# Sample-cache compression: the PE/DVE handshake is split from whole pairs into per-bank halves, with a reordered accumulation schedule

A Trainium2 kernel in raw Bass, reviewed for correctness before it was run.

## The reference

~~~python
import jax, jax.numpy as jnp
from jax import lax
import numpy as np
D_MODEL = 1024
BATCH = 1
SEQ = 1024
DEPTH = 2
DEC_BATCH = 8
DEC_SEQ = 4
PAST_LEN = 2048
PAGE_SIZE = 128
N_EVEN = (DEPTH + 1) // 2
N_ODD = DEPTH // 2
W_CONV = D_MODEL // 2
CONV_WIDTH = 31
N_HEADS = 8
HEAD_DIM = 64
KV_HEADS = 2
GROUP = N_HEADS // KV_HEADS
W_ATTN = N_HEADS * HEAD_DIM
KV_W = 2 * KV_HEADS * HEAD_DIM
CMP_STRIDE = 16
CMP_BLOCK = 2 * CMP_STRIDE
SEL_BLOCK = 64
N_SEL = 16
WINDOW = 512
Q_BLOCK = 128
W_POOL = D_MODEL
POOL_WINDOWS = (2, 4, 8, 16)
N_POOL_GROUPS = 4
POOL_GROUP_W = W_POOL // N_POOL_GROUPS
POOL_MAX = 16
LN_EPS = 1e-5
NEG_INF = -1e30
SEL_FORCE = 1e9
DEEPNORM_ALPHA = (2 * DEPTH) ** 0.25
DEEPNORM_BETA = (8 * DEPTH) ** -0.25
EVEN_SPLITS = (W_CONV, W_CONV, W_CONV, W_ATTN, KV_W, KV_W, KV_W, 3 * N_HEADS, W_ATTN)
E_IN = 3 * W_CONV + 2 * W_ATTN + 3 * KV_W + 3 * N_HEADS
kernel_name = 'hybrid_conv_nsa_pool_decoder_step'
def layer_norm(x, g, b):
    xf = x.astype(jnp.float32)
    mu = xf.mean(-1, keepdims=True)
    var = jnp.square(xf - mu).mean(-1, keepdims=True)
    y = (xf - mu) * lax.rsqrt(var + LN_EPS) * g.astype(jnp.float32) + b.astype(jnp.float32)
    return y.astype(x.dtype)
def masked_softmax(s, mask):
    s = jnp.where(mask, s.astype(jnp.float32), NEG_INF)
    return jax.nn.softmax(s, axis=-1) * mask
def even_project(x, w_in):
    B, T, _ = x.shape
    h = jnp.einsum('btd,de->bte', x, w_in)
    offsets = np.cumsum(EVEN_SPLITS)[:-1].tolist()
    a_val, a_glu, a_gate, q, kv_c, kv_s, kv_w, g, b_gate = jnp.split(h, offsets, axis=-1)
    kv_shape = (B, T, 2, KV_HEADS, HEAD_DIM)
    u = a_val * jax.nn.sigmoid(a_glu)
    return (u, a_gate, q.reshape(B, T, N_HEADS, HEAD_DIM), kv_c.reshape(kv_shape),
            kv_s.reshape(kv_shape), kv_w.reshape(kv_shape), g.reshape(B, T, N_HEADS, 3), b_gate)
def conv_branch(u_ext, a_gate, conv_w, conv_b, ln_g, ln_b):
    y = lax.conv_general_dilated(u_ext, conv_w[:, None, :], (1,), 'VALID',
                                 dimension_numbers=('NWC', 'WIO', 'NWC'),
                                 feature_group_count=W_CONV) + conv_b
    return jax.nn.silu(layer_norm(y, ln_g, ln_b)) * jax.nn.silu(a_gate)
def compress_kv(kv, w_cmp):
    B, L = kv.shape[:2]
    n_ch = L // CMP_STRIDE
    ch = kv[:, :n_ch * CMP_STRIDE].reshape(B, n_ch, CMP_STRIDE, 2, KV_HEADS, HEAD_DIM)
    kc = (jnp.einsum('bnjchd,jchd->bnchd', ch[:, :-1], w_cmp[:CMP_STRIDE])
          + jnp.einsum('bnjchd,jchd->bnchd', ch[:, 1:], w_cmp[CMP_STRIDE:]))
    kc_end = jnp.arange(n_ch - 1) * CMP_STRIDE + (CMP_BLOCK - 1)
    return kc[:, :, 0], kc[:, :, 1], kc_end
def select_blocks(kv):
    B, L = kv.shape[:2]
    ns = -(-L // SEL_BLOCK)
    kv = jnp.pad(kv, ((0, 0), (0, ns * SEL_BLOCK - L), (0, 0), (0, 0), (0, 0)))
    kv = kv.reshape(B, ns, SEL_BLOCK, 2, KV_HEADS, HEAD_DIM).transpose(3, 0, 4, 1, 2, 5)
    return kv[0], kv[1]
def nsa_block(q, g, q_pos, kc, vc, kc_end, ks, vs, kw, vw, kw_pos):
    B, Q = q.shape[:2]
    qg = q.reshape(B, Q, KV_HEADS, GROUP, HEAD_DIM) * (HEAD_DIM ** -0.5)
    s_c = jnp.einsum('bqhgd,bnhd->bhgqn', qg, kc)
    p_c = masked_softmax(s_c, kc_end[None, :] <= q_pos[:, None])
    o_c = jnp.einsum('bhgqn,bnhd->bqhgd', p_c.astype(vc.dtype), vc)
    ns, nc = ks.shape[2], kc.shape[1]
    per = SEL_BLOCK // CMP_STRIDE
    p_grp = jnp.pad(p_c.sum(2), ((0, 0), (0, 0), (0, 0), (0, per * ns - nc)))
    score = p_grp.reshape(B, KV_HEADS, Q, ns, per)[..., :per - 1].sum(-1)
    blk = jnp.arange(ns)[None, :]
    cur = (q_pos // SEL_BLOCK)[:, None]
    forced = (blk == 0) | ((blk >= cur - 1) & (blk <= cur))
    score = jnp.where(forced, SEL_FORCE, jnp.where(blk <= cur, score, -SEL_FORCE))
    n_top = min(N_SEL, ns)
    _, idx = lax.top_k(score, n_top)
    bi = jnp.arange(B)[:, None, None, None]
    hi = jnp.arange(KV_HEADS)[None, :, None, None]
    n_keys = n_top * SEL_BLOCK
    k_sel = ks[bi, hi, idx].reshape(B, KV_HEADS, Q, n_keys, HEAD_DIM)
    v_sel = vs[bi, hi, idx].reshape(B, KV_HEADS, Q, n_keys, HEAD_DIM)
    pos_sel = (idx[..., None] * SEL_BLOCK + jnp.arange(SEL_BLOCK)).reshape(B, KV_HEADS, Q, n_keys)
    s_s = jnp.einsum('bqhgd,bhqnd->bhgqn', qg, k_sel)
    p_s = masked_softmax(s_s, (pos_sel <= q_pos[:, None])[:, :, None])
    o_s = jnp.einsum('bhgqn,bhqnd->bqhgd', p_s.astype(v_sel.dtype), v_sel)
    rel = q_pos[:, None] - kw_pos[None, :]
    s_w = jnp.einsum('bqhgd,bwhd->bhgqw', qg, kw)
    p_w = masked_softmax(s_w, (rel >= 0) & (rel < WINDOW) & (kw_pos[None, :] >= 0))
    o_w = jnp.einsum('bhgqw,bwhd->bqhgd', p_w.astype(vw.dtype), vw)
    gq = jax.nn.sigmoid(g.reshape(B, Q, KV_HEADS, GROUP, 3).astype(jnp.float32)).astype(q.dtype)
    o = gq[..., 0:1] * o_c + gq[..., 1:2] * o_s + gq[..., 2:3] * o_w
    return o.reshape(B, Q, W_ATTN)
def mixer_out(a_out, b_out, b_gate, w_out):
    h = jnp.concatenate([a_out, b_out * jax.nn.silu(b_gate)], axis=-1)
    return jnp.einsum('bte,ed->btd', h, w_out)
def even_prompt(x, w_in, w_cmp, conv_w, conv_b, ln_g, ln_b, w_out):
    B, T, _ = x.shape
    u, a_gate, q, kv_c, kv_s, kv_w, g, b_gate = even_project(x, w_in)
    u_ext = jnp.pad(u, ((0, 0), (CONV_WIDTH - 1, 0), (0, 0)))
    a_out = conv_branch(u_ext, a_gate, conv_w, conv_b, ln_g, ln_b)
    kc, vc, kc_end = compress_kv(kv_c, w_cmp)
    ks, vs = select_blocks(kv_s)
    kw_pad = jnp.pad(kv_w, ((0, 0), (WINDOW, 0), (0, 0), (0, 0), (0, 0)))
    n_qb = T // Q_BLOCK
    q_b = jnp.swapaxes(q.reshape(B, n_qb, Q_BLOCK, N_HEADS, HEAD_DIM), 0, 1)
    g_b = jnp.swapaxes(g.reshape(B, n_qb, Q_BLOCK, N_HEADS, 3), 0, 1)
    def query_block(args):
        i, q_i, g_i = args
        start = i * Q_BLOCK
        kw_i = lax.dynamic_slice_in_dim(kw_pad, start, WINDOW + Q_BLOCK, axis=1)
        q_pos = start + jnp.arange(Q_BLOCK)
        kw_pos = start - WINDOW + jnp.arange(WINDOW + Q_BLOCK)
        return nsa_block(q_i, g_i, q_pos, kc, vc, kc_end, ks, vs, kw_i[:, :, 0], kw_i[:, :, 1], kw_pos)
    b_out = lax.map(query_block, (jnp.arange(n_qb), q_b, g_b))
    b_out = jnp.swapaxes(b_out, 0, 1).reshape(B, T, W_ATTN)
    y = mixer_out(a_out, b_out, b_gate, w_out)
    return y, kv_c, kv_s, kv_w[:, -min(WINDOW, T):], u_ext[:, -(CONV_WIDTH - 1):]
def even_sample(x, cache_c, cache_s, win_buf, conv_buf, page_table, w_in, w_cmp, conv_w, conv_b, ln_g, ln_b, w_out):
    B, T, _ = x.shape
    past_len = page_table.shape[1] * cache_c.shape[1]
    u, a_gate, q, kv_c, kv_s, kv_w, g, b_gate = even_project(x, w_in)
    u_ext = jnp.concatenate([conv_buf.astype(u.dtype), u], axis=1)
    a_out = conv_branch(u_ext, a_gate, conv_w, conv_b, ln_g, ln_b)
    def paged_rows(cache, new):
        past = cache[page_table].reshape((B, past_len) + cache.shape[2:])
        return jnp.concatenate([past.astype(new.dtype), new], axis=1)
    kc, vc, kc_end = compress_kv(paged_rows(cache_c, kv_c), w_cmp)
    ks, vs = select_blocks(paged_rows(cache_s, kv_s))
    win_ext = jnp.concatenate([win_buf.astype(kv_w.dtype), kv_w], axis=1)
    w_len = win_ext.shape[1]
    q_pos = past_len + jnp.arange(T)
    kw_pos = past_len + T - w_len + jnp.arange(w_len)
    b_out = nsa_block(q, g, q_pos, kc, vc, kc_end, ks, vs, win_ext[:, :, 0], win_ext[:, :, 1], kw_pos)
    y = mixer_out(a_out, b_out, b_gate, w_out)
    return y, kv_c, kv_s, win_ext[:, -min(WINDOW, w_len):], u_ext[:, -(CONV_WIDTH - 1):]
def pool_mixer(x, buf, pos0, w_in, w_grp, scale, w_out):
    B, T, _ = x.shape
    v, gate = jnp.split(jnp.einsum('btd,de->bte', x, w_in), 2, axis=-1)
    P = POOL_MAX - 1
    ext = jnp.concatenate([buf.astype(v.dtype), v], axis=1)
    cs = jnp.pad(jnp.cumsum(ext.astype(jnp.float32), axis=1), ((0, 0), (1, 0), (0, 0)))
    pos = pos0 + jnp.arange(T)
    means = []
    for gi, w in enumerate(POOL_WINDOWS):
        c0, c1 = gi * POOL_GROUP_W, (gi + 1) * POOL_GROUP_W
        win_sum = cs[:, P + 1:P + 1 + T, c0:c1] - cs[:, P + 1 - w:P + 1 - w + T, c0:c1]
        cnt = jnp.minimum(pos + 1, w).astype(jnp.float32)[None, :, None]
        means.append(win_sum / cnt)
    mean = jnp.stack(means, axis=2)
    d = (mean - v.reshape(B, T, N_POOL_GROUPS, POOL_GROUP_W).astype(jnp.float32)).astype(v.dtype)
    mixed = jnp.einsum('btgc,gce->btge', d, w_grp).reshape(B, T, W_POOL) * scale
    y = jnp.einsum('bte,ed->btd', mixed * jax.nn.silu(gate), w_out)
    return y, ext[:, -P:]
def setup_inputs(seed: int = 0) -> dict:
    key = jax.random.key(seed)
    ks = jax.random.split(key, 24)
    n_pages = PAST_LEN // PAGE_SIZE
    n_phys = (DEC_BATCH * n_pages * 5) // 4
    win_buf = min(WINDOW, PAST_LEN)
    nrm = jax.random.normal
    f32 = jnp.float32
    page_table = jax.random.permutation(ks[0], n_phys)[:DEC_BATCH * n_pages].reshape(DEC_BATCH, n_pages).astype(jnp.int32)
    cache_shape = (N_EVEN, n_phys, PAGE_SIZE, 2, KV_HEADS, HEAD_DIM)
    return {
        'x_prompt': nrm(ks[1], (BATCH, SEQ, D_MODEL), f32),
        'x_sample': nrm(ks[2], (DEC_BATCH, DEC_SEQ, D_MODEL), f32),
        'cache_kv_cmp': nrm(ks[3], cache_shape, f32),
        'cache_kv_sel': nrm(ks[4], cache_shape, f32),
        'state_win_kv': nrm(ks[5], (N_EVEN, DEC_BATCH, win_buf, 2, KV_HEADS, HEAD_DIM), f32),
        'state_conv': 0.5 * nrm(ks[6], (N_EVEN, DEC_BATCH, CONV_WIDTH - 1, W_CONV), f32),
        'state_pool': nrm(ks[7], (N_ODD, DEC_BATCH, POOL_MAX - 1, W_POOL), f32),
        'page_table': page_table,
        'w_in_even': nrm(ks[8], (N_EVEN, D_MODEL, E_IN), f32) * D_MODEL ** -0.5,
        'w_cmp': (1.0 + 0.1 * nrm(ks[9], (N_EVEN, CMP_BLOCK, 2, KV_HEADS, HEAD_DIM), f32)) / CMP_BLOCK,
        'conv_w': nrm(ks[10], (N_EVEN, CONV_WIDTH, W_CONV), f32) * CONV_WIDTH ** -0.5,
        'conv_b': 0.02 * nrm(ks[11], (N_EVEN, W_CONV), f32),
        'conv_ln_g': 1.0 + 0.05 * nrm(ks[12], (N_EVEN, W_CONV), f32),
        'conv_ln_b': 0.02 * nrm(ks[13], (N_EVEN, W_CONV), f32),
        'w_out_even': nrm(ks[14], (N_EVEN, W_CONV + W_ATTN, D_MODEL), f32) * (W_CONV + W_ATTN) ** -0.5 * DEEPNORM_BETA,
        'w_in_odd': nrm(ks[15], (N_ODD, D_MODEL, 2 * W_POOL), f32) * D_MODEL ** -0.5,
        'w_pool_grp': nrm(ks[16], (N_ODD, N_POOL_GROUPS, POOL_GROUP_W, POOL_GROUP_W), f32) * POOL_GROUP_W ** -0.5,
        'pool_scale': 1.0 + 0.05 * nrm(ks[17], (N_ODD, W_POOL), f32),
        'w_out_odd': nrm(ks[18], (N_ODD, W_POOL, D_MODEL), f32) * W_POOL ** -0.5 * DEEPNORM_BETA,
        'ln_g': 1.0 + 0.05 * nrm(ks[19], (DEPTH, D_MODEL), f32),
        'ln_b': 0.02 * nrm(ks[20], (DEPTH, D_MODEL), f32),
    }
def reference(x_prompt, x_sample, cache_kv_cmp, cache_kv_sel, state_win_kv, state_conv, state_pool, page_table,
              w_in_even, w_cmp, conv_w, conv_b, conv_ln_g, conv_ln_b, w_out_even,
              w_in_odd, w_pool_grp, pool_scale, w_out_odd, ln_g, ln_b):
    xp, xs = x_prompt, x_sample
    past_len = page_table.shape[1] * cache_kv_cmp.shape[2]
    kvc_p, kvs_p, win_p, conv_p, pool_p = [], [], [], [], []
    kvc_s, kvs_s, win_s, conv_s, pool_s = [], [], [], [], []
    for layer in range(DEPTH):
        j = layer // 2
        if layer % 2 == 0:
            dp, a1, a2, a3, a4 = even_prompt(xp, w_in_even[j], w_cmp[j], conv_w[j], conv_b[j],
                                             conv_ln_g[j], conv_ln_b[j], w_out_even[j])
            ds, b1, b2, b3, b4 = even_sample(xs, cache_kv_cmp[j], cache_kv_sel[j], state_win_kv[j], state_conv[j],
                                             page_table, w_in_even[j], w_cmp[j], conv_w[j], conv_b[j],
                                             conv_ln_g[j], conv_ln_b[j], w_out_even[j])
            kvc_p.append(a1); kvs_p.append(a2); win_p.append(a3); conv_p.append(a4)
            kvc_s.append(b1); kvs_s.append(b2); win_s.append(b3); conv_s.append(b4)
        else:
            buf0 = jnp.zeros((xp.shape[0], POOL_MAX - 1, W_POOL), xp.dtype)
            dp, a5 = pool_mixer(xp, buf0, 0, w_in_odd[j], w_pool_grp[j], pool_scale[j], w_out_odd[j])
            ds, b5 = pool_mixer(xs, state_pool[j], past_len, w_in_odd[j], w_pool_grp[j], pool_scale[j], w_out_odd[j])
            pool_p.append(a5); pool_s.append(b5)
        xp = layer_norm(DEEPNORM_ALPHA * xp + dp, ln_g[layer], ln_b[layer])
        xs = layer_norm(DEEPNORM_ALPHA * xs + ds, ln_g[layer], ln_b[layer])
    return (xp, xs,
            jnp.stack(kvc_p), jnp.stack(kvs_p), jnp.stack(win_p), jnp.stack(conv_p), jnp.stack(pool_p),
            jnp.stack(kvc_s), jnp.stack(kvs_s), jnp.stack(win_s), jnp.stack(conv_s), jnp.stack(pool_s))
_drawn_inputs = setup_inputs
def setup_inputs(seed=0):
    import zlib
    import numpy as np
    out = dict(_drawn_inputs(seed))
    spreads = {}
    factors = {'cache_kv_cmp': 8.0,
     'cache_kv_sel': 8.0,
     'w_cmp': 8.0,
     'conv_b': 8.0,
     'conv_ln_g': 8.0,
     'conv_ln_b': 27.746,
     'pool_scale': 6.212}
    for name, (base, spread) in spreads.items():
        noise = np.random.default_rng([zlib.crc32(name.encode()), seed]).standard_normal(out[name].shape)
        drawn = base * np.exp(spread * noise) if base else spread * noise
        out[name] = __import__('jax').numpy.asarray(drawn.astype(out[name].dtype))
    for name, factor in factors.items():
        out[name] = (out[name] * factor).astype(out[name].dtype)
    return out
~~~

## The kernel before

This version passed the check below.

Parts that the change does not touch are left out, as marked.

~~~python
from contextlib import ExitStack
import numpy as np
import concourse.bass as bass
from concourse import mybir
F32 = mybir.dt.float32
F32R = mybir.dt.float32r
BF16 = mybir.dt.bfloat16
I32 = mybir.dt.int32
ALU = mybir.AluOpType
ACT = mybir.ActivationFunctionType
AX = mybir.AxisListType.X
P = 128
D = 1024
SEQ = 1024
DB, DS = 8, 4
NSAMP = DB * DS
T = SEQ + NSAMP
CH = T // 3
KT = D // P
NTT = SEQ // P + 1
WC = 512
CW = 31
HD = 64
GROUP = 4
PAST, PAGE = 2048, 128
NPG = PAST // PAGE
CSTR = 16
NCP = SEQ // CSTR - 1
NCS = (PAST + DS) // CSTR - 1
SELB = 64
NBLK = PAST // SELB
NFREE = NBLK - 2
NPICK = 16 - 3
WIN = 512
PMAX = 16
ALPHA = 4.0 ** 0.25
EPS = 1e-5
NEG = -1e30
SCALE = HD ** -0.5
O_VAL, O_GLU, O_AG, O_Q, O_KV, O_G, O_BG = 0, 512, 1024, 1536, 2048, 2816, 2840
E_IN = 3352
UW = CW - 1 + SEQ
US = CW - 1 + DS
VW = PMAX - 1 + SEQ
VS = PMAX - 1 + DS
NM = 26
M_KV, M_Q, M_AG, M_G, M_BG = 8, 14, 18, 22, 23
NPAIR = 32
PAIRS = (0, 5, 5, 5, 5, 3, 3, 3, 3)
LOW_DVE = (10, 25)
def width(m):
    return 24 if m == M_G else P
def tok(tt):
    return slice(tt * P, min(tt * P + P, T))
def ntok(tt):
    return min(P, T - tt * P)
def program(nc, x_prompt, x_sample, cache_kv_cmp, cache_kv_sel, state_win_kv, state_conv, state_pool, page_table,
            w_in_even, w_cmp, conv_w, conv_b, conv_ln_g, conv_ln_b, w_out_even, w_in_odd, w_pool_grp, pool_scale,
            w_out_odd, ln_g, ln_b, y_prompt, y_sample, o_kvc_p, o_kvs_p, o_win_p, o_conv_p, o_pool_p,
            o_kvc_s, o_kvs_s, o_win_s, o_conv_s, o_pool_s):
    ctx = ExitStack()
    with ctx:
        ctx.enter_context(nc.allow_non_contiguous_dma("small rows and relayouts"))
        base = (nc.sbuf_base + 31) // 32 * 32
        arena = ctx.enter_context(nc.sbuf_tensor("arena", [P, (206016 + 6368) // 4], F32))
        def at(name, shape, dt, off):
            return nc.alloc_sbuf_tensor_at(name, shape, dt, offset=base + off)
        def sems(*names):
            return [ctx.enter_context(nc.semaphore(n)) for n in names]
        dram = lambda name, shape, dt=F32: nc.dram_tensor(name, shape, dt, kind="Internal").ap()
        gate_dram = dram("sample_gates", [DB, 8, DS, 3])
        x1_dram = dram("layer0_out", [T, D])
        PS = ctx.enter_context(nc.psum_tensor("PS", [P, 8, 512], F32))
        XH = at("XH", [P, KT, T], F32R, 0)
        XL = at("XL", [P, KT, T], F32R, 33792)
        XHf, XLf = XH[:].bitcast(F32), XL[:].bitcast(F32)
        Q = at("Q", [P, 4, T], F32, 67584)
        BG = at("BG", [P, 4, T], F32, 84480)
        KV = at("KV", [P, 6, T], F32, 101376)
        U = at("U", [P, 4, UW + DB * US], F32, 126720)
        AG = [at(f"AG{i}", [P, T], F32, o) for i, o in enumerate((126720, 132032, 193632, 197856))]
        Y = at("Y", [P, 4, T], F32, 147936)
        WRAW = at("WRAW", [P, 2, KT, P], F32, 164832)
        WH = at("WH", [P, 2, KT, P], F32R, 173024)
        WL = at("WL", [P, 2, KT, P], F32R, 181216)
        SIG = at("SIG", [P, T], F32, 189408)
        CTMP = at("CTMP", [P, 2048], F32, 67584)
        ACC = at("ACC", [P, 2, DB, P], F32, 193632)
        AB = at("AB", [P, P], F32, 75776)
        XC = at("XC", [P, 2, 4, 1024], F32, 67584)
        XIN = [at(f"XIN{i}", [P, D], F32, o) for i, o in enumerate(
            [101376 + 4096 * i for i in range(3)] + [147936 + 4096 * i for i in range(4)] + [189408, 121344])]
        ROWS = at("ROWS", [34, 512], F32, 101376 + 12288)
        WCR = at("WCR", [32, 256], F32, 101376 + 14336)
        PSR = at("PSR", [8, P], F32, 101376 + 15360)
        STC = at("STC", [120, 2, 512], F32, 101376 + 15872)
        cur = [206528]
        def const(name, shape, dt=F32):
# ... lines 99 to 101 left out
            return t
        ident = const("ident", [P, P])
        mask_cmp = const("mask_cmp", [P, 120], BF16)
        meanm = const("meanm", [P, P])
        SM = const("SM", [P, 208])
        ULAST_AT = cur[0]
        ULAST = const("ULAST", [P, 4, 62])
        idxf = const("idxf", [P, 56])
        idx = const("idx", [P, 50], I32)
        GTOK_AT = cur[0]
        GTOK = const("GTOK", [P, NTT, 24])
        KCT = const("KCT", [P, 2, 64])
        STAT = const("STAT", [P, 48])
        EPSC = const("EPSC", [P, 1])
        assert cur[0] <= 206016 + 6368, cur[0]
        VC = at("VC", [64, P], F32, ULAST_AT)
        CWT = SM[:, 0:136].rearrange("p (i k) -> p i k", i=4)
        WCT = SM[:, 136:200].rearrange("p (x j) -> p x j", x=2)
        PSC = SM[:, 200:208]
# ... lines 121 to 124 left out
        s_xc = sems("s_xc0", "s_xc1")
        (s_cpt, s_cp, s_past, s_kcts, s_vcn) = sems("s_cpt", "s_cp", "s_past", "s_kcts", "s_vcn")
        (s_wh, s_wl, s_mm, s_ev, s_u, s_cv, s_conv) = sems(
            "s_wh", "s_wl", "s_mm", "s_ev", "s_u", "s_cv", "s_conv")
# ... lines 129 to 139 left out
        UROW = at("UROW", [32, 2, 512], F32, 202304)
        G = at("G", [24, T], F32, 97152)
        KVROW = at("KVROW", [P, SEQ // P, 512], F32, 84480)
        KWROW = at("KWROW", [P, 4, P], F32, 189408)
        SROW = at("SROW", [NSAMP, 512], F32, 191456)
        KCTS = at("KCTS", [P, DB, P], F32, 101376)
        VCN = at("VCN", [P, DB, P], F32, 105600)
        SMP = at("SMP", [P, 2, DS, DB], F32, GTOK_AT)
        NSQ = 5
        SQ = at("SQ", [P, NSQ, CH], F32, 136256)
        RSTD = at("RSTD", [P, 3, CH], F32, 136256 + NSQ * CH * 4)
        LN_BANK = ((6, 7, 6), (7, 6, 7))
        TM = at("TM", [P, NTT, 768], F32, 164832)
# ... lines 153 to 177 left out
        for m in range(NM + 1):
            cnt[m % 2] += 16 * len(mm_cols(m))
            raw_need[m] = cnt[m % 2]
        def flat(banks):
# ... lines 182 to 184 left out
        def sp_program(sp):
            sp.dma_start(ROWS[0:CW, :], conv_w[0]).then_inc(s_rows, 16)
            for r, v in enumerate((conv_b, conv_ln_g, conv_ln_b)):
                sp.dma_start(ROWS[CW + r:CW + r + 1, :], v).then_inc(s_rows, 16)
            sp.dma_start(WCR[:, :], w_cmp[0].rearrange("j x g d -> j (x g d)")).then_inc(s_rows, 16)
# ... lines 190 to 246 left out
        def pool_program(po):
# ... lines 248 to 252 left out
            for r in range(8):
                po.dma_start(idx[r::8, 0:8], page_table.rearrange("b n -> n b")).then_inc(s_pt, 16)
            link(po.memset(ident[:, :], 0.0))
            po.affine_select(out=ident[:, :], in_=ident[:, :], compare_op=ALU.not_equal, fill=1.0, base=0,
                             pattern=[[-1, P]], channel_multiplier=1).then_inc(s_const, 1)
            link(po.iota(idx[:, 48:49], pattern=[[0, 1]], base=0, channel_multiplier=1))
            po.memset(meanm[:, :], 1.0 / WC).then_inc(s_const, 1)
            link(po.memset(mask_cmp[:, :], 0.0))
            link(po.affine_select(out=mask_cmp[:, :], in_=mask_cmp[:, :], compare_op=ALU.is_ge, fill=NEG,
                                  base=CSTR * 56 - 2 * CSTR + 1, pattern=[[-CSTR, 120]], channel_multiplier=1))
            def gather(n):
                if n >= 2:
                    po.wait_ge(s_cpt, 4 * (n - 1))
                for b in range(4):
                    o = 8 + 8 * (n % 4) + 4 * (n // 4) + b
                    po.indirect_dma_start(out=XC[:, n % 2, b, :], out_offset=None, in_=cmp_quarters,
                                          in_offset=bass.IndirectOffsetOnAxis(ap=idx[:, o:o + 1], axis=0))\
                        .then_inc(s_xc[n % 2], 16)
            po.wait_ge(s_idx, 1)
            low(po, 0)
            po.wait_ge(s_xt, 12)
            gather(0)
            def glu(i):
                po.wait_ge(s_ev, 2 + 2 * i + 2)
                po.tensor_tensor(U[:, i, CW - 1:UW], U[:, i, CW - 1:UW], SIG[:, 0:SEQ], ALU.mult)
# ... lines 278 to 299 left out
        def act_program(act):
# ... lines 301 to 318 left out
            def evac(m):
                b0 = 3 * (m % 2)
                three = PS[:, b0:b0 + 3, 0:CH]
                act.wait_ge(s_mm, m + 1)
                if m < M_KV and m % 2 == 0:
                    i = m // 2
                    act.activation(U[:, i, CW - 1:CW - 1 + 2 * CH].rearrange("p (a c) -> p a c", a=2),
# ... lines 326 to 376 left out
            def past(a):
                act.wait_ge(s_past, a + 1)
                act.activation(VCN[0:NCS, 4 * a:4 * a + 4, :], PS[0:NCS, 7 - a, :].rearrange("p (b n) -> p b n", b=4), ACT.Copy)\
                    .then_inc(s_vcn, 1)
            for m in range(NM + 1):
# ... lines 382 to 391 left out
                elif m == 19:
                    act.activation(KCTS[:, :, :], ACC[:, 0, :, :], ACT.Copy).then_inc(s_kcts, 1)
                    past(0)
                    past(1)
# ... lines 396 to 427 left out
        def dve_program(v):
# ... lines 429 to 435 left out
            v.memset(EPSC[:, :], EPS)
            v.memset(ACC[:, :, :, NCS:P], 0.0)
            v.wait_ge(s_pt, 16 * 8)
            link(v.tensor_copy(idxf[:, 0:8], idx[:, 0:8]))
            v.wait_ge(s_pool, 2)
            link(v.tensor_scalar(idx[:, 49:50], idx[:, 48:49], 7, None, ALU.bitwise_and))
            link(v.tensor_copy(idxf[:, 9:10], idx[:, 49:50]))
            link(v.tensor_scalar(idxf[:, 10:11], idxf[:, 9:10], 4.0, None, ALU.mult))
            link(v.tensor_scalar(idxf[:, 16:24], idxf[:, 0:8], 32.0, idxf[:, 10:11], ALU.mult, ALU.add))
            for q in range(1, 4):
                v.tensor_scalar(idxf[:, 16 + 8 * q:24 + 8 * q], idxf[:, 16:24], float(q), None, ALU.add)
            link(v.tensor_scalar(idxf[:, 48:56], idxf[:, 0:8], 8.0, idxf[:, 9:10], ALU.mult, ALU.add))
            v.tensor_copy(idx[:, 8:48], idxf[:, 16:56]).then_inc(s_idx, 1)
            v.wait_ge(s_small, 1)
# ... lines 450 to 452 left out
                    n = 2 * tt + hf
                    v.wait_ge(s_xh, n + 1)
                    v.tensor_tensor(XL[:, 4 * hf:4 * hf + 4, tok(tt)],
                                    PS[:, 3 + 2 * (tt % 2) + hf, :].rearrange("p (k t) -> p k t", k=4)[:, :, 0:ntok(tt)],
                                    XHf[:, 4 * hf:4 * hf + 4, tok(tt)], ALU.subtract).then_inc(s_xl, 1)
            for a in range(2):
                v.wait_ge(s_small, 2 + a)
                for i in range(4):
                    ins = v.tensor_copy(samples(U[:, i, UW:])[:, 4 * a:4 * a + 4, 0:CW - 1],
                                        PS[:, 6 + a, 120 * i:120 * i + 120].rearrange("p (b t) -> p b t", b=4))
            ins.then_inc(s_stcu, 1)
            def compress(p):
                group, j = p // 16, p % 16
                v.wait_ge(s_cpt, p + 1)
                for w in range(2):
                    for x in range(2):
                        n = 4 * p + 2 * w + x
                        if n % 64 >= 2:
                            v.wait_ge(s_cp, n - 1)
                        acc = ACC[:, x, 4 * group:4 * group + 4, 0:NCS]
                        rows = PS[:, 6 + x, :].rearrange("p (b n) -> p b n", b=4)[:, :, w:w + NCS]
                        weight = WCT[:, x, 16 * w + j:16 * w + j + 1]
                        if j == 0 and w == 0:
                            ins = v.tensor_scalar(acc, rows, weight, None, ALU.mult)
                        else:
                            ins = v.scalar_tensor_tensor(acc, rows, weight, acc, ALU.mult, ALU.add)
                        ins.then_inc(s_cp, 1)
            def compress_prompt():
                v.wait_ge(s_ev, 2 + M_KV + 2)
                for x in range(2):
                    for w in range(2):
                        link(v.tensor_tensor(CTMP[:, 0:1024].rearrange("p (n j) -> p n j", j=CSTR),
                                             KV[:, x, 0:SEQ].rearrange("p (n j) -> p n j", j=CSTR),
                                             WCT[:, x, 16 * w:16 * w + 16].unsqueeze(1).to_broadcast([P, SEQ // CSTR, CSTR]),
                                             ALU.mult))
                        link(v.tensor_reduce(AB[:, 64 * w:64 * w + 64],
                                             CTMP[:, 0:1024].rearrange("p (n j) -> p n j", j=CSTR), AX, ALU.add))
                    v.tensor_tensor(KCT[:, x, 0:NCP], AB[:, 0:NCP], AB[:, 65:128], ALU.add).then_inc(s_kct, 1)
                    v.wait_ge(s_kct, x + 1)
            def conv_samples():
                flat_tmp = CTMP[:, 0:2 * DS * DB * CW]
                for a in range(2):
# ... lines 495 to 501 left out
                    link(v.tensor_reduce(SMP[:, :, :, :].rearrange("p i t b -> p (i t b)"),
                                         flat_tmp.rearrange("p (x k) -> p x k", k=CW), AX, ALU.add))
                    for il in range(2):
                        i = 2 * a + il
                        ins = v.tensor_scalar(Y[:, i, SEQ:T].rearrange("p (b t) -> p t b", t=DS), SMP[:, il, :, :],
                                              CWT[:, i, CW:CW + 1], None, ALU.add)
                    link(ins)
                v.sem_inc(s_cs, 1)
            TAPS = [(pair, t, i) for pair in range(2) for t in range(1, CW) for i in (2 * pair, 2 * pair + 1)]
            done = [0]
            def taps(n):
                for c in range(done[0], min(done[0] + n, len(TAPS))):
                    pair, t, i = TAPS[c]
                    src, dst = U[:, i, t:t + SEQ], Y[:, i, 0:SEQ]
                    if t == 1:
                        v.wait_ge(s_tap0, i + 1)
                    else:
                        v.wait_ge(s_cv, c - 1)
                    v.scalar_tensor_tensor(dst, src, CWT[:, i, t:t + 1], dst, ALU.mult, ALU.add).then_inc(s_cv, 1)
                    done[0] = c + 1
                    if done[0] % (2 * (CW - 1)) == 0:
                        v.wait_ge(s_cv, done[0])
                        v.sem_inc(s_conv, 2)
            def low_next(m):
                if LOW_DVE[0] <= m < LOW_DVE[1]:
                    v.wait_ge(s_wl, m)
                    low(v, m)
            for m in range(1, 9):
                for n in range(PAIRS[m]):
                    compress(sum(PAIRS[:m]) + n)
                    if m >= 5:
                        taps(1)
            for m in range(9, LOW_DVE[1] - 1):
                taps(1 if m in (10, 11) else 3)
                low_next(m + 1)
                if m == 10:
                    compress_prompt()
                elif m == 11:
                    v.wait_ge(s_u, 4)
                    conv_samples()
                else:
                    taps(5)
            taps(len(TAPS))
            for c in range(3):
                v.wait_ge(s_mean, c + 1)
# ... lines 547 to 560 left out
        def pe_program(pe):
            pe.wait_ge(s_const, 2)
            pe.wait_ge(s_rows, 16 * 6)
            for i in range(4):
                pe.transpose(PS[:, 7, 34 * i:34 * i + 34], ROWS[:, i * P:i * P + P], ident[0:34, 0:34])
            for x in range(2):
                pe.transpose(PS[:, 7, 136 + 32 * x:168 + 32 * x], WCR[:, x * P:x * P + P], ident[0:32, 0:32])
            pe.transpose(PS[:, 7, 200:208], PSR[:, :], ident[0:8, 0:8]).then_inc(s_small, 1)
            def turn_x(tt):
                n = ntok(tt)
                pe.wait_ge(s_xin[tt], 16)
                for hf in range(2):
                    if tt >= 2:
                        pe.wait_ge(s_xl, 2 * (tt - 2) + hf + 1)
                    for j in range(4):
                        ins = pe.transpose(PS[:, 3 + 2 * (tt % 2) + hf, j * P:j * P + n],
                                           XIN[tt][0:n, (4 * hf + j) * P:(4 * hf + j + 1) * P], ident[0:n, 0:n])
                    ins.then_inc(s_xt, 1)
            def compress(p):
                load, group, j = p // 4, p // 16, p % 4
                if p == 0:
                    pe.wait_ge(s_stcu, 1)
                else:
                    pe.wait_ge(s_cp, 4 * p)
                if j == 0:
                    pe.wait_ge(s_xc[load % 2], 64 * (load // 2 + 1))
                for x in range(2):
                    for b in range(4):
                        ins = pe.transpose(PS[:, 6 + x, b * P:b * P + P],
                                           XC[:, load % 2, b, 256 * j + P * x:256 * j + P * x + P], ident[:, :])
                ins.then_inc(s_cpt, 1)
            def block(m, kk, cs=range(3)):
                slot, mcols = m % 2, width(m)
                for n, (w, x) in enumerate(((WH, XH), (WH, XL), (WL, XH))):
                    for c in cs:
                        ins = pe.matmul(PS[0:mcols, 3 * slot + c, 0:CH], w[:, slot, kk, 0:mcols], x[:, kk, c * CH:(c + 1) * CH],
                                        start=(kk == 0 and n == 0), stop=(kk == KT - 1 and n == 2))
                return ins
            for c in range(3):
                for tt in range(3 * c, 3 * c + 3):
                    turn_x(tt)
                if c == 2:
                    pe.wait_ge(s_stc, 16)
                    pe.wait_ge(s_smalle, 1)
                    for a in range(2):
                        if a == 0:
                            pe.wait_ge(s_xl, 16)
                        for i in range(4):
                            ins = pe.transpose(PS[:, 6 + a, 120 * i:120 * i + 120], STC[:, a, i * P:i * P + P],
                                               ident[0:120, 0:120])
                        ins.then_inc(s_small, 1)
                pe.wait_ge(s_xl, 6 * c + 6)
                if c == 0:
                    pe.wait_ge(s_wl, 1)
                for kk in range(KT):
                    ins = block(0, kk, (c,))
            ins.then_inc(s_mm, 1)
            def mean(c):
# ... lines 619 to 626 left out
                    pe.wait_ge(s_yc, 2)
                elif c == 1:
                    pe.wait_ge(s_yc, 3)
                else:
                    pe.wait_ge(s_stdc, 1)
                for i in range(4):
                    pe.wait_ge(s_sq, 4 * c + i + 1)
                    pe.matmul(PS[:, LN_BANK[1][c], 0:CH], meanm[:, :], SQ[:, (4 * c + i) % NSQ, :], start=(i == 0),
                              stop=(i == 3)).then_inc(s_sqr, 1)
            def one(m, between=()):
                pe.wait_ge(s_wl, m + 1)
                pe.wait_ge(s_ev, m + 1)
                for kk in range(KT):
                    for n in range(PAIRS[m] if m < len(PAIRS) else 0):
                        if kk == n * KT // PAIRS[m]:
                            compress(sum(PAIRS[:m]) + n)
                    for k, f, c in between:
                        if k == kk:
                            f(c)
                    ins = block(m, kk)
                ins.then_inc(s_mm, 1)
            def turn_rows(n):
                if n >= 2:
                    pe.wait_ge(s_rowc, n - 1)
                for x in range(4):
                    if n < 8:
                        out, src = PS[:, 6 + n % 2, x * P:x * P + P], KV[:, x, tok(n)]
                    elif n == 8:
                        out, src = PS[:, 6, x * P:x * P + P], KV[:, 4, tok(4 + x)]
                    else:
                        out, src = PS[0:NSAMP, 7, x * P:x * P + P], KV[:, x, SEQ:T]
                    ins = pe.transpose(out, src, ident[:, :])
                ins.then_inc(s_rowt, 1)
            def turn_past(a):
                for b in range(4):
                    ins = pe.transpose(PS[0:NCS, 7 - a, b * P:b * P + P], ACC[:, 1, 4 * a + b, 0:NCS], ident[:, :])
                ins.then_inc(s_past, 1)
            for m in range(1, 15):
                one(m)
            pe.wait_ge(s_cp, 4 * NPAIR)
            pe.wait_ge(s_ev, 2 + M_Q)
            for m in range(14, 19):
# ... lines 669 to 679 left out
            for i in range(4):
                pe.transpose(PS[0:CW - 1, 6, i * P:i * P + P], ULAST[:, i, 0:CW - 1], ident[:, :])
                ins = pe.transpose(PS[0:NSAMP, 7, i * P:i * P + P], ULAST[:, i, CW - 1:], ident[:, :])
            ins.then_inc(s_ut, 1)
            one(21)
            pe.wait_ge(s_ue, 2)
            pe.wait_ge(s_kct, 2)
            pe.transpose(PS[0:NCP, 6, 0:P], KCT[:, 1, 0:NCP], ident[:, :]).then_inc(s_vct, 1)
            one(M_G)
            one(23)
            pe.wait_ge(s_ev, 2 + M_G + 1)
            for tt in range(NTT):
                n = ntok(tt)
                ins = pe.transpose(PS[0:n, 7, 24 * tt:24 * tt + 24], G[:, tok(tt)], ident[0:24, 0:24])
            ins.then_inc(s_gt, 1)
            pe.wait_ge(s_vc, 1)
# ... lines 696 to 703 left out
            for n in range(5):
                if n == 4:
                    pe.wait_ge(s_stdc, 3)
                    for j, x in enumerate((3, 4, 5)):
                        ins = pe.transpose(PS[0:NSAMP, 7, j * P:j * P + P], KV[:, x, SEQ:T], ident[:, :])
                else:
                    if n == 3:
                        pe.wait_ge(s_stdc, 2)
                    for t in range(2):
                        for a in range(2):
                            ins = pe.transpose(PS[:, 3 + n, (2 * t + a) * P:(2 * t + a) * P + P], KV[:, 3 + 2 * a, tok(2 * n + t)],
                                               ident[:, :])
                ins.then_inc(s_tmt, 1)
            pe_late(pe)
        (s_sc, s_nm, s_exp, s_rc, s_scl, s_tpt, s_pted, s_ptea, s_pv, s_om, s_oh, s_ol) = sems(
            "s_sc", "s_nm", "s_exp", "s_rc", "s_scl", "s_tpt", "s_pted", "s_ptea", "s_pv", "s_om", "s_oh", "s_ol")
        PRS = at("PRS", [P, GROUP, SEQ], F32, 16896)
        PRW = at("PRW", [P, GROUP, WIN + P], F32, 50688)
        PRC = at("PRC", [P, GROUP, 64], F32, 60928)
        PT = at("PT", [P, 2, 512], F32, 61952)
        MASKC = at("MASKC", [P, SEQ], BF16, 202976)
        MASKW = at("MASKW", [P, WIN + P], BF16, 205024)
        NMX, DEN, RCP = (STAT[:, 12 * i:12 * i + 12] for i in range(3))
        CMPB, SELBR, WINB = 0, 1, 2
        UNITS = [(qt, gp, br) for qt in range(SEQ // P) for gp in range(2) for br in (SELBR, WINB, CMPB)]
        NP = 2 * len(UNITS)
        NO = 2 * (SEQ // P)
        QBD = at("QBD", [P, DB, 32], F32, 122496)
        SE = at("SE", [P, 64], F32, 124320)
        GR = STAT[:, 36:42].rearrange("p (a c) -> p a c", a=2)
        TCOL = SE[:, 6:7]
# ... lines 735 to 737 left out
        EMX, ENM, EDN, ERC = (SE[:, 27 + 4 * i:31 + 4 * i] for i in range(4))
        TI = at("TI", [P, 8], I32, 124320 + 256)
        NEWM = at("NEWM", [P, 2, NSAMP], F32, 124608)
        PTN = at("PTN", [NSAMP, 2, 64], F32, 124864)
        LOW = at("LOW", [P, 8], F32, 125376)
        GSM = at("GSM", [P, P], F32, 192480)
        LT = at("LT", [P, NFREE, NFREE], F32, 114048)
        RG = at("RG", [P, NFREE, NFREE], F32, 192480)
        RE = at("RE", [P, NFREE, NFREE], F32, 196096)
        RING = at("RING", [P, 2, 4096], F32, 126720)
        KTS = at("KTS", [P, 2, 512], F32, 114048)
        SS = at("SS", [P, PAST + NSAMP], F32, 192480)
        SW = at("SW", [P, WIN + NSAMP], F32, 200800)
        PTS = at("PTS", [P, 16, 64], F32, 159488)
        PTW = at("PTW", [P, 4, 64], F32, 163584)
# ... lines 753 to 765 left out
        def nkeys(u):
            return NCP if UNITS[u][2] == CMPB else P * len(key_tiles(u))
        def banks_each(u):
            return -(-nkeys(u) // 512)
        def probs(u, x, k0, n):
            return {SELBR: PRS, WINB: PRW, CMPB: PRC}[UNITS[u][2]][:, x, k0:k0 + n]
        def mask_of(u):
            qt, _, br = UNITS[u]
            n = nkeys(u)
            if br == CMPB:
                return mask_cmp[:, 56 - 8 * qt:56 - 8 * qt + NCP]
            if br == WINB and qt >= 4:
                return MASKW[:, :]
            return MASKC[:, SEQ - n:SEQ]
        PV_PARTS = 4
        SAMPLE = [(("csc",), 6000, 1600), (("cmax",), 0, 0), (("cexp",), 0, 0), (("cnorm",), 0, 0),
                   (("gs",), 4000, 600), (("take", ("gs",)), 0, 0), (("pct",), 1500, 300), (("take", ("pct",)), 0, 0)]
        SAMPLE += [(("rank", a, n), 2000, 0) for a in range(2) for n in range(3)]
        for gi in range(4):
            for i in range(5):
                for b in (2 * gi, 2 * gi + 1):
                    first = i == 0 and b == 2 * gi
                    SAMPLE += [(("kt", b, i), (16000 if gi else 2000) if first else 1000, 600), (("take", ("kt", b, i)), 0, 0)]
                SAMPLE += [(("sc", gi, i), 1000, 700), (("take", ("sc", gi, i)), 0, 0)]
# ... lines 790 to 800 left out
        BANK7.insert(0, ("csc",))
        filled = {x: n + 1 for n, x in enumerate(BANK7)}
        def emptied(x):
            if x == ("csc",):
                return s_cex, 2
            return s_xe, filled[x] - (filled[x] > filled[("csc",)])
        ORDER = []
        turn_unit, unit_last_turn, scores_end = [], {}, {}
        todo = [(u, i) for u in range(len(UNITS)) for i in range(len(key_tiles(u)))]
        at_ns, pair, since, later, to_exp, to_rcp, scaled = 0, 0, 0, [], [], [], -1
        nxt_sample, sample_at = 0, SAMPLE[0][1]
        LAG = 5000
        FIRST_H = 4
        while pair < NP or todo or nxt_sample < len(SAMPLE):
            if pair == NP and not todo:
                at_ns = max(at_ns, sample_at)
            while nxt_sample < len(SAMPLE) and sample_at <= at_ns:
                x, _, cost = SAMPLE[nxt_sample]
                ORDER.append(x)
                at_ns += cost
                nxt_sample += 1
                if nxt_sample < len(SAMPLE):
                    sample_at = at_ns + SAMPLE[nxt_sample][1]
            if pair == NP and not todo:
                ORDER += later
                later = []
                continue
            u, i = todo[0] if todo else (len(UNITS), 0)
            slot_free = pair < NP and (pair // 2 < 3 or pair // 2 - 3 < u)
            ready = todo and scaled >= 2 * u + 1 and (at_ns - scores_end[u] >= LAG or not slot_free)
            exp_now, rcp_now, to_rcp, to_exp = to_exp, to_rcp, to_exp, []
            if ready and (since < 2 or not slot_free):
                ORDER.append(("T", len(turn_unit), u, i))
                turn_unit.append(u)
                unit_last_turn[u] = len(turn_unit) - 1
                todo.pop(0)
                at_ns += 1050
# ... lines 838 to 849 left out
            scaled = max([scaled] + rcp_now)
            if pair == NP and to_exp:
                ORDER += [("C", p) for p in to_rcp] + [("E", NP - 1), ("C", NP - 1)]
                scaled, to_exp, to_rcp = NP - 1, [], []
            ORDER += later
            later = [("O", u // 3)] if turned_branch else []
            if pair == NP and not todo:
                ORDER.append(("F",))
        ORDER += later
        for n, x in enumerate([("H", i) for i in range(4)] + [("gather", 0), ("prep",)]):
            ORDER.insert(FIRST_H + 2 * n, x)
        ORDER.insert(FIRST_H + 40, ("prep2",))
        NB = 4
# ... lines 863 to 882 left out
        def pe_attention(pe):
            pending = [None]
            def values(t, u, i):
                qt, gp, br = UNITS[u]
# ... lines 887 to 906 left out
            def sample(x):
# ... lines 908 to 985 left out
                elif x[0] == "ot":
                    bank7_free(x)
                    pe.transpose(PS[:, 7, 0:P], OS[:, x[1], :], ident[:, :]).then_inc(s_xf, 1)
            pe.wait_ge(s_ev, 2 + NM + 1)
            for ev in ORDER:
                if ev == ("S", 1):
                    values_copied(pe)
                if ev[0] == "S":
# ... lines 994 to 998 left out
                    for b in range(0, nk, 512):
                        w = min(512, nk - b)
                        for h in range(2):
                            hb, j = HD * h, 2 * p + h
                            if b == 0 and row_waits[j] >= 0:
                                pe.wait_ge(s_exp, row_waits[j] + 1)
                            keys = {SELBR: KV[hb:hb + HD, 2, :], WINB: KV[hb:hb + HD, 4, :], CMPB: KCT[hb:hb + HD, 0, :]}[br]
# ... lines 1006 to 1027 left out
        def evacuate_turn(eng, copy, t, u, sem):
# ... lines 1029 to 1031 left out
            rows = NCP if UNITS[u][2] == CMPB else P
            copy(PT[0:rows, t % 2, :], PS[0:rows, 4 + t % 2, :]).then_inc(sem, 1)
        def act_attention(act):
            copy = lambda o, i: act.activation(o, i, ACT.Copy)
# ... lines 1036 to 1044 left out
            def sample(x):
# ... lines 1046 to 1057 left out
                elif x[0] == "take" and x[1][0] in ("pct", "kt", "pt"):
                    x = x[1]
                    act.wait_ge(s_xf, filled[x] - len([y for y in BANK7[:filled[x]] if y[0] == "pv"]))
                    if x[0] == "pct":
                        ins = copy(PTC[:, :, :], PS[:, 7, 0:2 * P].rearrange("p (a r) -> p a r", a=2))
# ... lines 1063 to 1079 left out
        def dve_attention(v, link):
            def recip(p):
# ... lines 1082 to 1086 left out
                v.reciprocal(RCP[:, c:c + 2], d).then_inc(s_rc, 1)
            def lowest(out, in0, mask, acc):
                return v.tensor_tensor_reduce(out=out, in0=in0, in1=mask, scale=-SCALE, scalar=1e27, op0=ALU.add, op1=ALU.min,
                                              accum_out=acc)
            def sample(x):
                if x[0] == "cmax":
# ... lines 1093 to 1096 left out
                    link(ins)
                    v.tensor_scalar(ENM[:, 0:2], EMX[:, 0:2], -SCALE, None, ALU.mult).then_inc(s_cnm, 1)
                elif x[0] == "cnorm":
                    for a in range(2):
                        v.wait_ge(s_cex, a + 1)
                        link(v.reciprocal(ERC[:, a:a + 1], EDN[:, a:a + 1]))
                        v.tensor_scalar(PC[:, a, 0:NCS], PC[:, a, 0:NCS], ERC[:, a:a + 1], None, ALU.mult).then_inc(s_pcn, 1)
                elif x == ("take", ("gs",)):
                    v.wait_ge(s_gr, 32)
# ... lines 1106 to 1111 left out
                    for a in range(2):
                        v.tensor_scalar(PC[:, a, :], PC[:, a, :], GR[:, a, 0:1], None, ALU.mult).then_inc(s_pcg, 1)
                    v.wait_ge(s_pcg, 2)
                elif x[0] == "rank":
# ... lines 1116 to 1141 left out
                elif x[0] == "take" and x[1][0] in ("sc", "new", "pv", "ot"):
# ... lines 1143 to 1145 left out
                    if x[0] == "pv":
                        v.wait_ge(s_pvb, gi + 1)
                        v.tensor_copy(OS[r, a, :], PS[r, 7, 0:P]).then_inc(s_xe, 1)
                        return
                    v.wait_ge(s_xf, filled[x] - len([y for y in BANK7[:filled[x]] if y[0] == "pv"]))
                    if x[0] == "sc" and x[2] < 4:
                        i = x[2]
# ... lines 1153 to 1310 left out
        WOH = at("WOH", [P, KT, D], F32R, 67584)
        WOL = at("WOL", [P, KT, D], F32R, 101376)
        WOR = [at("WOR0", [P, 4, D], F32, 134144), at("WOR1", [P, 4, D], F32, 139520)]
        XR = [at("XR0", [P, 2, D], F32, 150528), at("XR1", [P, 2, D], F32, 155904)]
        R = [at("R0", [P, 3, D], F32, 134144), at("R1", [P, 3, D], F32, 139520)]
        GB = at("GB", [P, 2, D], F32, 189408)
        BST = at("BST", [P, 2, 16], F32, 197600)
        names = ("wor0", "wor1", "wor2", "wor3", "woh", "wol", "wod", "gb", "xr0", "xr1", "y", "res", "var", "std", "nrm", "aff", "xt",
                 "xh", "xl", "st0", "st1", "st2", "rq")
        OUT = dict(zip(names, sems(*[f"s_o_{n}" for n in names])))
        LEFT = dict(wor0=48, wor1=48, wor2=48, wor3=48, woh=KT, wol=KT // 2, gb=32, xr0=16 * 5, xr1=16 * 4, y=NTT, res=NTT, var=NTT, std=NTT,
# ... lines 1322 to 1331 left out
        RES_IN = (x_rows, x1_rows)
        RES_OUT = (x1_rows, y_rows)
        W_OUT = (w_out_even[0], w_out_odd[0])
# ... lines 1335 to 1418 left out
        def dve_out(v, link, layer):
# ... lines 1420 to 1427 left out
            for tt in range(NTT):
# ... lines 1429 to 1441 left out
                link(v.bn_aggr(st[:, 12:14], st[:, 0:12].rearrange("p (a c) -> p a c", a=2)))
                v.tensor_scalar(st[:, 14:15], st[:, 13:14], EPS, None, ALU.add).then_inc(s["var"], 1)
                if layer == 0 and tt >= 3:
                    low(tt - 3)
# ... lines 1446 to 1469 left out
        def pool_out(po, layer):
            s = OUT
            wait_out(po, layer, "gb", 32)
            for tt in range(NTT):
# ... lines 1474 to 1476 left out
                wait_out(po, layer, "rq", tt + 1)
                po.tensor_tensor(r, r, GB[0:ntok(tt), 1, :], ALU.add).then_inc(s["aff"], 1)
        V = at("V", [P, KT, VW + DB * VS], F32, 67584)
        GT = at("GT", [P, KT, T], F32, 105696)
        SA = at("SA", [P, VW + DB * VS], F32, 139488)
        SB = at("SB", [P, VW + DB * VS], F32, 144256)
        GRAW = at("GRAW", [P, 8, 256], F32, 149056)
        VLAST = at("VLAST", [P, KT, 47], F32, 157248)
        STP = at("STP", [120, D], F32, 197728)
        VROW = at("VROW", [NSAMP, 2, D], F32, 197728)
        GH = at("GH", [P, 8, 256], F32R, 173024)
        GL = at("GL", [P, 8, 256], F32R, 181216)
        RT = at("RT", [P, 16], F32, 158784)
        RTI = at("RTI", [P, 16], F32, 158848)
# ... lines 1491 to 1722 left out
_INS = ['x_prompt', 'x_sample', 'cache_kv_cmp', 'cache_kv_sel', 'state_win_kv', 'state_conv', 'state_pool', 'page_table',
        'w_in_even', 'w_cmp', 'conv_w', 'conv_b', 'conv_ln_g', 'conv_ln_b', 'w_out_even', 'w_in_odd', 'w_pool_grp',
        'pool_scale', 'w_out_odd', 'ln_g', 'ln_b']
_OUTS = [(1, SEQ, D), (DB, DS, D),
         (1, 1, SEQ, 2, 2, HD), (1, 1, SEQ, 2, 2, HD), (1, 1, WIN, 2, 2, HD), (1, 1, CW - 1, WC), (1, 1, PMAX - 1, D),
         (1, DB, DS, 2, 2, HD), (1, DB, DS, 2, 2, HD), (1, DB, WIN, 2, 2, HD), (1, DB, CW - 1, WC), (1, DB, PMAX - 1, D)]
def kernel(**inputs):
# ... lines 1730 to 1733 left out
    for name in _INS:
        a = np.ascontiguousarray(inputs[name])
        arrays["in_" + name] = a
        args.append(nc.dram_tensor("in_" + name, a.shape, mybir.dt.from_np(a.dtype), kind="ExternalInput").ap())
    for i, shape in enumerate(_OUTS):
        args.append(nc.dram_tensor(f"out_{i}", shape, F32, kind="ExternalOutput").ap())
# ... lines 1740 to 1743 left out
~~~

## The change

The compression of the paged cache turns XC on the PE into PSUM banks 6 and 7 and lets the DVE accumulate weighted rows into ACC. Previously the PE waited for all four DVE steps of a pair before it refilled both banks. The change hands over each bank on its own: the PE refills the K bank while the DVE still works on the V bank, using a shared schedule `CP_STEPS` and its positions `cp_after`. The transposes are also spread more finely between the matmul groups, so that neither engine waits long for the other.

~~~diff
--- before.py
+++ after.py
@@ -47,8 +47,10 @@
 M_KV, M_Q, M_AG, M_G, M_BG = 8, 14, 18, 22, 23
 NPAIR = 32
 PAIRS = (0, 5, 5, 5, 5, 3, 3, 3, 3)
 LOW_DVE = (10, 25)
+CP_STEPS = [x for p in range(NPAIR + 1) for x in ((p, 0, 0), (p - 1, 1, 1), (p, 0, 1), (p, 1, 0)) if 0 <= x[0] < NPAIR]
+cp_after = {x: n + 1 for n, x in enumerate(CP_STEPS)}
 def width(m):
     return 24 if m == M_G else P
 def tok(tt):
     return slice(tt * P, min(tt * P + P, T))
@@ -261,9 +263,9 @@
             link(po.affine_select(out=mask_cmp[:, :], in_=mask_cmp[:, :], compare_op=ALU.is_ge, fill=NEG,
                                   base=CSTR * 56 - 2 * CSTR + 1, pattern=[[-CSTR, 120]], channel_multiplier=1))
             def gather(n):
                 if n >= 2:
-                    po.wait_ge(s_cpt, 4 * (n - 1))
+                    po.wait_ge(s_cpt, 8 * (n - 1))
                 for b in range(4):
                     o = 8 + 8 * (n % 4) + 4 * (n // 4) + b
                     po.indirect_dma_start(out=XC[:, n % 2, b, :], out_offset=None, in_=cmp_quarters,
                                           in_offset=bass.IndirectOffsetOnAxis(ap=idx[:, o:o + 1], axis=0))\
@@ -461,23 +463,24 @@
                     ins = v.tensor_copy(samples(U[:, i, UW:])[:, 4 * a:4 * a + 4, 0:CW - 1],
                                         PS[:, 6 + a, 120 * i:120 * i + 120].rearrange("p (b t) -> p b t", b=4))
             ins.then_inc(s_stcu, 1)
             def compress(p):
+                for q, x, w in ((p, 0, 0), (p - 1, 1, 1), (p, 0, 1), (p, 1, 0)):
+                    if 0 <= q < NPAIR:
+                        compress_half(q, x, w)
+            def compress_half(p, x, w):
                 group, j = p // 16, p % 16
-                v.wait_ge(s_cpt, p + 1)
-                for w in range(2):
-                    for x in range(2):
-                        n = 4 * p + 2 * w + x
-                        if n % 64 >= 2:
-                            v.wait_ge(s_cp, n - 1)
-                        acc = ACC[:, x, 4 * group:4 * group + 4, 0:NCS]
-                        rows = PS[:, 6 + x, :].rearrange("p (b n) -> p b n", b=4)[:, :, w:w + NCS]
-                        weight = WCT[:, x, 16 * w + j:16 * w + j + 1]
-                        if j == 0 and w == 0:
-                            ins = v.tensor_scalar(acc, rows, weight, None, ALU.mult)
-                        else:
-                            ins = v.scalar_tensor_tensor(acc, rows, weight, acc, ALU.mult, ALU.add)
-                        ins.then_inc(s_cp, 1)
+                v.wait_ge(s_cpt, 2 * p + x + 1)
+                if cp_after[(p, x, w)] > 2:
+                    v.wait_ge(s_cp, cp_after[(p, x, w)] - 2)
+                acc = ACC[:, x, 4 * group:4 * group + 4, 0:NCS]
+                rows = PS[:, 6 + x, :].rearrange("p (b n) -> p b n", b=4)[:, :, w:w + NCS]
+                weight = WCT[:, x, 16 * w + j:16 * w + j + 1]
+                if j == 0 and w == 0:
+                    ins = v.tensor_scalar(acc, rows, weight, None, ALU.mult)
+                else:
+                    ins = v.scalar_tensor_tensor(acc, rows, weight, acc, ALU.mult, ALU.add)
+                ins.then_inc(s_cp, 1)
             def compress_prompt():
                 v.wait_ge(s_ev, 2 + M_KV + 2)
                 for x in range(2):
                     for w in range(2):
@@ -530,8 +533,9 @@
                 for n in range(PAIRS[m]):
                     compress(sum(PAIRS[:m]) + n)
                     if m >= 5:
                         taps(1)
+            compress(NPAIR)
             for m in range(9, LOW_DVE[1] - 1):
                 taps(1 if m in (10, 11) else 3)
                 low_next(m + 1)
                 if m == 10:
@@ -575,24 +579,26 @@
                     for j in range(4):
                         ins = pe.transpose(PS[:, 3 + 2 * (tt % 2) + hf, j * P:j * P + n],
                                            XIN[tt][0:n, (4 * hf + j) * P:(4 * hf + j + 1) * P], ident[0:n, 0:n])
                     ins.then_inc(s_xt, 1)
-            def compress(p):
-                load, group, j = p // 4, p // 16, p % 4
+            def compress(p, x):
+                load, j = p // 4, p % 4
                 if p == 0:
                     pe.wait_ge(s_stcu, 1)
                 else:
-                    pe.wait_ge(s_cp, 4 * p)
+                    pe.wait_ge(s_cp, cp_after[(p - 1, x, 1)])
                 if j == 0:
                     pe.wait_ge(s_xc[load % 2], 64 * (load // 2 + 1))
-                for x in range(2):
-                    for b in range(4):
-                        ins = pe.transpose(PS[:, 6 + x, b * P:b * P + P],
-                                           XC[:, load % 2, b, 256 * j + P * x:256 * j + P * x + P], ident[:, :])
+                for b in range(4):
+                    ins = pe.transpose(PS[:, 6 + x, b * P:b * P + P],
+                                       XC[:, load % 2, b, 256 * j + P * x:256 * j + P * x + P], ident[:, :])
                 ins.then_inc(s_cpt, 1)
-            def block(m, kk, cs=range(3)):
+            def block(m, kk, cs=range(3), halves=()):
                 slot, mcols = m % 2, width(m)
                 for n, (w, x) in enumerate(((WH, XH), (WH, XL), (WL, XH))):
+                    for step, p, side in halves:
+                        if step == 3 * kk + n:
+                            compress(p, side)
                     for c in cs:
                         ins = pe.matmul(PS[0:mcols, 3 * slot + c, 0:CH], w[:, slot, kk, 0:mcols], x[:, kk, c * CH:(c + 1) * CH],
                                         start=(kk == 0 and n == 0), stop=(kk == KT - 1 and n == 2))
                 return ins
@@ -635,16 +641,15 @@
                               stop=(i == 3)).then_inc(s_sqr, 1)
             def one(m, between=()):
                 pe.wait_ge(s_wl, m + 1)
                 pe.wait_ge(s_ev, m + 1)
+                pairs = PAIRS[m] if m < len(PAIRS) else 0
+                halves = [(h * 3 * KT // (2 * pairs), sum(PAIRS[:m]) + h // 2, h % 2) for h in range(2 * pairs)]
                 for kk in range(KT):
-                    for n in range(PAIRS[m] if m < len(PAIRS) else 0):
-                        if kk == n * KT // PAIRS[m]:
-                            compress(sum(PAIRS[:m]) + n)
                     for k, f, c in between:
                         if k == kk:
                             f(c)
-                    ins = block(m, kk)
+                    ins = block(m, kk, halves=halves)
                 ins.then_inc(s_mm, 1)
             def turn_rows(n):
                 if n >= 2:
                     pe.wait_ge(s_rowc, n - 1)
~~~

## The check

The check is the build for the chip, then a run in the instruction-level simulator with its race detector on. The run must end, and the outputs must be finite and agree with the reference within bounds. The ways it can end:

A. it passes
B. a data race: two accesses to the same memory (SBUF, PSUM or DRAM) that nothing orders, a PSUM bank conflict among them
C. a semaphore race: a wait that different increments can meet, or an increment or clear that is not ordered with a wait and can change what the wait sees
D. deadlock or hang: instructions wait on each other for ever, whether the build finds the cycle, the simulator stops, or the run times out
E. NaN or inf turns up in an output or on the way
F. wrong values: finite, but they differ from the reference by more than the check allows
G. a read of memory that was never written or still holds another tile's data, or an access out of bounds
H. the build refuses the kernel: no space, an operand or instruction that the hardware rules do not allow, or a check of the builder such as low-precision accumulation
I. the chip stops the program with an error

## The review, before the run

**Schedule.** `CP_STEPS` gives 128 steps. They begin (0,0,0)=1, (0,0,1)=2, (0,1,0)=3, (1,0,0)=4, (0,1,1)=5, (1,0,1)=6, (1,1,0)=7. They end (31,0,1)=126, (31,1,0)=127, (31,1,1)=128. The DVE issues in this order, because `compress(p)` walks the same tuple and `compress(NPAIR)` issues the tail.

**ACC read-after-write on the DVE (least trusted).** Each `scalar_tensor_tensor` step reads and rewrites `ACC[:, x, 4 * group:4 * group + 4, 0:NCS]`. The only `s_cp` wait of a step on the DVE is `v.wait_ge(s_cp, cp_after[(p, x, w)] - 2)`, so step n knows that step n-2 has completed. This is enough only while x alternates.

- In the middle it alternates: 4 is x=0, 5 is x=1, 6 is x=0, 7 is x=1. Each step depends on the one two back.
- At the start, (-1,1,1) is filtered out, so steps 1 and 2 are both x=0. Step 1 is the `tensor_scalar` that writes ACC[:,0,0:4]. Step 2 is the `scalar_tensor_tensor` that reads it back. `cp_after` is 2, the test `> 2` is false, and no `s_cp` wait is issued. Its `s_cpt` wait has value 1, already met for step 1, so nothing orders the two.
- At the end, (32,0,0) is filtered out, so steps 127 and 128 are both x=1. Step 128 waits for 126, not 127. A tap lies between them, but its wait is on `s_cv` and covers neither step.

The old order alternated x from the first step, so the distance-two wait always sufficed. DVE program order is not a fence: the Trainium skill's page "VectorE: DVE Perf Modes" says the drain between two DVE operations does not make a same-engine read-after-write safe. The rest of the kernel follows this, with `link(...)` around dependent DVE operations and `s_cv, c - 1` for taps. The race detector should object at step 2, early in block m=1.

**Group change, p=16.** Step 64 starts a fresh accumulator with `tensor_scalar`. Step 65, (15,1,1), waits for 63. Step 66 waits for 64. Safe.

**PSUM banks 6 and 7.** The PE refills bank 6+x after `s_cp >= cp_after[(p - 1, x, 1)]`, the last reader of that bank; earlier readers are lower in the count. The DVE reads after `s_cpt >= 2 * p + x + 1`, which matches one increment per half. Pair 0 waits for `s_stcu` in both halves. Safe.

**XC reuse.** The last half of load n-2 is pair 4(n-1)-1, x=1, giving `s_cpt` = 8(n-1). That is exactly the new gather wait. Safe.

**Totals.** `s_cp` reaches 128 = `4 * NPAIR` and `s_cpt` reaches 64. The PE's later wait still fits, and CTMP and AB, which overlay XC, are written only after step 128 has waited for all 64 halves. Each count has one producing engine.

**Half placement.** With 5 pairs the steps are 0,2,4,7,9,12,14,16,19,21; with 3 they are 0,4,8,12,16,20. All are below 24 and distinct, so no half is lost. With 0 pairs the list is empty and the division is never evaluated. Transposes between accumulating matmuls write other banks.

**Deadlock.** PE (p,0) needs (p-1,0,1), and PE (p,1) needs (p-1,1,1), which follows (p,0,0) on the DVE; the PE has already issued (p,0). There is no cycle in the handshake itself. From m=5, PE (p,1) also waits behind the tap after pair p-1. Pair 22's second half, in m=5, therefore needs `s_tap0` at 2, one block earlier than before. The producer of `s_tap0` is not shown; if it ran only after evacuating m=5, this would hang. It is a smaller risk and comes later than step 2.

**Numerics and shapes.** Per accumulator the addition order is unchanged, and views and dtypes are the same.

A 8%, B 80%, C 1%, D 6%, E 1%, F 2%, G 1%, H 1%, I 0%.

Forecast: B.

## The result

The version failed with a data race.

~~~text
RaceCondition: Single-core race (core 0)
READ(ACC_65) without proper synchronization with prior op WRITE(ACC_65) which is DVE instruction #41, but this READ is only synchronized with DVE instructions through #40.
Prior Instruction I-2647 : DVE TensorScalarPtr wait:S[s_cpt]>=1 out=[dt.float32@ACC_65_set:[[2048, 128], [128, 4], [1, 127]]] in=[dt.float32@PS_set+3072:[[4096, 128], [128, 4], [1, 127]], dt.float32@SM_84_set+136:[[208, 128], [1, 1]]] op0=AluOpType.mult reverse0=False op1=AluOpType.bypass reverse1=False apply_transpose=False is_tensor_scalar_addr=False is_scalar_tensor_tensor=False is_tensor_tensor_scan=False negate_second_output=False  update:S[s_cp]++1
Current Instruction I-2649 : DVE TensorScalarPtr wait:S[s_cpt]>=1 out=[dt.float32@ACC_65_set:[[2048, 128], [128, 4], [1, 127]]] in=[dt.float32@PS_set+3073:[[4096, 128], [128, 4], [1, 127]], dt.float32@SM_84_set+152:[[208, 128], [1, 1]], dt.float32@ACC_65_set:[[2048, 128], [128, 4], [1, 127]]] op0=AluOpType.mult reverse0=False op1=AluOpType.add reverse1=False apply_transpose=False is_tensor_scalar_addr=False is_scalar_tensor_tensor=True is_tensor_tensor_scan=False negate_second_output=False  update:S[s_cp]++1
~~~

## The repair

A later version passed the same check. Against the failing version:

~~~diff
--- before.py
+++ after.py
@@ -464,20 +464,22 @@
                                         PS[:, 6 + a, 120 * i:120 * i + 120].rearrange("p (b t) -> p b t", b=4))
             ins.then_inc(s_stcu, 1)
             def compress(p):
                 for q, x, w in ((p, 0, 0), (p - 1, 1, 1), (p, 0, 1), (p, 1, 0)):
                     if 0 <= q < NPAIR:
                         compress_half(q, x, w)
             def compress_half(p, x, w):
                 group, j = p // 16, p % 16
                 v.wait_ge(s_cpt, 2 * p + x + 1)
-                if cp_after[(p, x, w)] > 2:
-                    v.wait_ge(s_cp, cp_after[(p, x, w)] - 2)
+                if w:
+                    v.wait_ge(s_cp, cp_after[(p, x, 0)])
+                elif j:
+                    v.wait_ge(s_cp, cp_after[(p - 1, x, 1)])
                 acc = ACC[:, x, 4 * group:4 * group + 4, 0:NCS]
                 rows = PS[:, 6 + x, :].rearrange("p (b n) -> p b n", b=4)[:, :, w:w + NCS]
                 weight = WCT[:, x, 16 * w + j:16 * w + j + 1]
                 if j == 0 and w == 0:
                     ins = v.tensor_scalar(acc, rows, weight, None, ALU.mult)
                 else:
                     ins = v.scalar_tensor_tensor(acc, rows, weight, acc, ALU.mult, ALU.add)
                 ins.then_inc(s_cp, 1)
             def compress_prompt():
~~~

## Why

**The fault.** Step n of the new schedule waits only for step n-2: `v.wait_ge(s_cp, cp_after[(p, x, w)] - 2)`, and only when `cp_after[(p, x, w)] > 2`. That protects ACC as long as consecutive steps alternate between x=0 and x=1, because each `scalar_tensor_tensor` reads the accumulator that the previous step of the same x wrote.

`CP_STEPS` alternates in its middle but not at its ends. The filter `0 <= x[0] < NPAIR` removes (-1,1,1) from the first group. The list therefore begins (0,0,0)=1, (0,0,1)=2, (0,1,0)=3, and steps 1 and 2 both use x=0.

Step 1 is the `tensor_scalar` that first writes ACC[:,0,0:4]. Step 2 reads it back with weight w=1. Its `cp_after` is 2, so the guard is false and no `s_cp` wait is issued. Its `s_cpt` wait has the value 1 and concerns the PE only.

The message shows this pair:
- Both instructions carry `wait:S[s_cpt]>=1`, which is p=0, x=0.
- They read `PS_set+3072` and `PS_set+3073`. Bank 6 starts at 6·512 = 3072, and w shifts the read by one column.
- Their weights are at `SM_84_set+136` and `SM_84_set+152`, 16 columns apart, which is w=0 and w=1 at j=0.
- The second has `ACC_65_set` as input and output, and its update is `S[s_cp]++1`. It is "only synchronized with DVE instructions through #40", while the write is #41.

The same hole exists at the other end. The filter removes (32,0,0), so steps 127 (31,1,0) and 128 (31,1,1) both use x=1, and step 128 waits for 126. The run reported the first pair only. Whether the checker would also have objected at 128, with a tap between the two steps, is not run.

**The repair.** `if w:` with `v.wait_ge(s_cp, cp_after[(p, x, 0)])` names the true producer in place of a distance. Step 2 now waits for 1, and step 128 for 127. This cures the fault: the increment comes from the write that is read, and steps of `s_cp` come from the DVE alone, in order.

The `elif j:` branch is not part of the cure. For p ≥ 1 the positions are (p,0,0)=4p, (p,0,1)=4p+2, (p,1,0)=4p+3 and, up to p=30, (p,1,1)=4p+5. So `cp_after[(p - 1, x, 1)]` is again n-2, as before.

The branch does drop the waits of steps 3, 64 and 67. These are the j=0, w=0 starts, which do not read ACC. They write a range that no earlier step has written: x=1 of the first group, then the two x of the second group. Those waits guarded nothing, and the repaired version passed without them.

`s_cpt`, the gather count 8·(n-1), the PE's per-bank waits and the placement of the halves stayed as they were in the passing version, so they are not at fault.

**Not settled.** Nothing shows whether wrong values would have come out, since the race stopped the run.

## On a chip

The fault is real in principle on a chip: the Trainium skill's page "VectorE: DVE Perf Modes" reports that same-engine read-after-write without a semaphore returned stale data on trn2, and that the drain is no protection. Whether these two operations would show it is not settled: the page's measured cases are a per-partition scalar and a read of the tail just written, while here step 2 reads 4 x 127 elements in the order in which step 1 wrote them. The page also says one intervening DVE operation removed the staleness it measured, so the pair 127 and 128, with a tap between, looks less exposed.

## The review in hindsight

The review forecast B and named the instruction pair that the message reports. What decided it was numbering the schedule from its first element: "At the start, (-1,1,1) is filtered out, so steps 1 and 2 are both x=0", followed by evaluating the guard at 2 and finding no `s_cp` wait. It then held this against the old order, in which x alternated from the first step, so a distance of two was enough.

The second hole, step 128 waiting for 126, was also right by the code, and the repair changes that wait to 127; the run shows nothing about it separately. The side suspicion of a hang over `s_tap0` in m=5 did not materialise: the repaired version keeps the same order of halves and taps and passed. The review had ranked it as the smaller risk.

## What to carry to other kernels

When a software-pipelined schedule is filtered at its ends, number the first and last few steps, because a wait of the form "position minus two" can fail where the interleaving is incomplete. Write each wait as the position of the named producer, as the repaired version does with `cp_after[(p, x, 0)]`. Two dependent operations on the Vector engine still need a wait that covers the first, or an explicit drain, between them; program order there does not order them.
